# A change to a kernel

A Trainium2 kernel in Tile for eight cores. Each change is traced through the code before it is run; then its result is given, and at the end why.

## The reference

~~~python
import math
import jax, jax.numpy as jnp
from jax import lax
import numpy as np
D_MODEL = 1024
BATCH = 1
SEQ = 512
DEPTH = 2
N_META = 16
EXPAND = 2
D_INNER = EXPAND * D_MODEL
GLA_HEADS = 4
GLA_DK = D_INNER // 2
GLA_DV = D_INNER
GLA_HK = GLA_DK // GLA_HEADS
GLA_HV = GLA_DV // GLA_HEADS
GLA_RANK = 16
GLA_TAU = 16.0
GLA_CHUNK = 64
GLA_PROJ = 2 * GLA_DK + GLA_DV + D_INNER + GLA_RANK
DIFF_HEAD_DIM = 128
DIFF_HEADS = D_INNER // (2 * DIFF_HEAD_DIM)
DIFF_PROJ = 4 * D_INNER
DIFF_QBLOCK = 128
REL_BUCKETS = 32
REL_MAX_EXACT = 16
REL_MAX_DIST = 128
EPS = 1e-6
N_GLA = (DEPTH + 1) // 2
N_DIFF = DEPTH // 2
kernel_name = "hybrid_gla_diffattn_meta_trunk"
def rmsnorm(x, g):
    xf = x.astype(jnp.float32)
    y = xf * lax.rsqrt(jnp.mean(xf * xf, axis=-1, keepdims=True) + EPS)
    return (y * g.astype(jnp.float32)).astype(x.dtype)
def head_rms(o):
    return o * lax.rsqrt(jnp.mean(o * o, axis=-1, keepdims=True) + EPS)
def gla_chunk(S, inp):
    q, k, v, lg = inp
    c = q.shape[2]
    b = jnp.cumsum(lg, axis=2)
    causal = jnp.tril(jnp.ones((c, c), dtype=bool))
    rel = b[:, :, :, None, :] - b[:, :, None, :, :]
    decay = jnp.exp(jnp.where(causal[:, :, None], rel, -jnp.inf))
    attn = jnp.einsum('bhid,bhjd,bhijd->bhij', q, k, decay)
    o = (jnp.einsum('bhij,bhjv->bhiv', attn, v)
         + jnp.einsum('bhid,bhdv->bhiv', q * jnp.exp(b), S))
    b_last = b[:, :, -1:, :]
    S_new = (jnp.exp(b_last[:, :, 0, :])[..., None] * S
             + jnp.einsum('bhjd,bhjv->bhdv', k * jnp.exp(b_last - b), v))
    return S_new, o
def gla_branch(xn, w_in, w_gate_up, b_gate, gnorm, w_out):
    B, L, _ = xn.shape
    f32 = jnp.float32
    proj = xn @ w_in
    q, k, v, z, g_lr = jnp.split(
        proj, [GLA_DK, 2 * GLA_DK, 2 * GLA_DK + GLA_DV, 2 * GLA_DK + GLA_DV + D_INNER], axis=-1)
    lg = jax.nn.log_sigmoid((g_lr @ w_gate_up + b_gate).astype(f32)) / GLA_TAU
    def heads(t, hd):
        return t.astype(f32).reshape(B, L, GLA_HEADS, hd).transpose(0, 2, 1, 3)
    q = heads(q, GLA_HK) * (GLA_HK ** -0.5)
    k, lg, v = heads(k, GLA_HK), heads(lg, GLA_HK), heads(v, GLA_HV)
    S0 = jnp.zeros((B, GLA_HEADS, GLA_HK, GLA_HV), f32)
    S1, o_meta = gla_chunk(S0, (q[:, :, :N_META], k[:, :, :N_META],
                                v[:, :, :N_META], lg[:, :, :N_META]))
    n_chunks = (L - N_META) // GLA_CHUNK
    def chunks(t):
        t = t[:, :, N_META:]
        return jnp.moveaxis(t.reshape(B, GLA_HEADS, n_chunks, GLA_CHUNK, t.shape[-1]), 2, 0)
    _, o_real = lax.scan(gla_chunk, S1, (chunks(q), chunks(k), chunks(v), chunks(lg)))
    o_real = jnp.moveaxis(o_real, 0, 2).reshape(B, GLA_HEADS, L - N_META, GLA_HV)
    o = jnp.concatenate([o_meta, o_real], axis=2)
    o = head_rms(o.transpose(0, 2, 1, 3)).reshape(B, L, D_INNER) * gnorm.astype(f32)
    y = jax.nn.silu(z.astype(f32)) * o
    return (y.astype(xn.dtype) @ w_out)
def t5_bucket(n):
    nf = jnp.maximum(n, 1).astype(jnp.float32)
    large = REL_MAX_EXACT + (jnp.log(nf / REL_MAX_EXACT)
                             / math.log(REL_MAX_DIST / REL_MAX_EXACT)
                             * (REL_BUCKETS - REL_MAX_EXACT)).astype(jnp.int32)
    large = jnp.minimum(large, REL_BUCKETS - 1)
    return jnp.where(n < REL_MAX_EXACT, n, large)
def diff_branch(xn, w_in, lam_vecs, gnorm, w_out, rel_table, lambda_init):
    B, L, _ = xn.shape
    H, d = DIFF_HEADS, DIFF_HEAD_DIM
    f32 = jnp.float32
    proj = xn @ w_in
    q, k, v, z = jnp.split(proj, 4, axis=-1)
    lv = lam_vecs.astype(f32)
    lam = jnp.exp(jnp.sum(lv[0] * lv[1])) - jnp.exp(jnp.sum(lv[2] * lv[3])) + lambda_init
    n_blocks = -(-L // DIFF_QBLOCK)
    Lp = n_blocks * DIFF_QBLOCK
    pad = ((0, 0), (0, Lp - L), (0, 0))
    q = jnp.pad(q.astype(f32), pad).reshape(B, n_blocks, DIFF_QBLOCK, H, 2, d)
    q_blocks = q.transpose(1, 0, 3, 4, 2, 5)
    kh = jnp.pad(k.astype(f32), pad).reshape(B, Lp, H, 2, d).transpose(0, 2, 3, 1, 4)
    vh = jnp.pad(v.astype(f32), pad).reshape(B, Lp, H, 2 * d).transpose(0, 2, 1, 3)
    table = rel_table.astype(f32)
    kpos = jnp.arange(Lp, dtype=jnp.int32)
    scale = d ** -0.5
    def block(args):
        qb, start = args
        qpos = start + jnp.arange(DIFF_QBLOCK, dtype=jnp.int32)
        dist = qpos[:, None] - kpos[None, :]
        bias = jnp.moveaxis(table[t5_bucket(jnp.maximum(dist, 0))], -1, 0)
        s = jnp.einsum('bhpqd,bhpkd->bhpqk', qb, kh) * scale + bias[None, :, None]
        s = jnp.where(dist >= 0, s, -jnp.inf)
        p = jax.nn.softmax(s, axis=-1)
        a = p[:, :, 0] - lam * p[:, :, 1]
        return jnp.einsum('bhqk,bhkv->bhqv', a, vh)
    starts = jnp.arange(n_blocks, dtype=jnp.int32) * DIFF_QBLOCK
    o = lax.map(block, (q_blocks, starts))
    o = o.transpose(1, 0, 3, 2, 4).reshape(B, Lp, H, 2 * d)[:, :L]
    o = head_rms(o) * gnorm.astype(f32) * (1.0 - lambda_init)
    y = jax.nn.silu(z.astype(f32)) * o.reshape(B, L, D_INNER)
    return (y.astype(xn.dtype) @ w_out)
def setup_float32(seed: int = 0) -> dict:
    key = jax.random.key(0)
    ks = jax.random.split(key, 16)
    nrm = jax.random.normal
    f32 = jnp.float32
    return {
        "x": nrm(ks[0], (BATCH, SEQ, D_MODEL), f32),
        "meta": nrm(ks[1], (N_META, D_MODEL), f32),
        "g_norm": 1.0 + 0.02 * nrm(ks[2], (DEPTH, D_MODEL), f32),
        "gla_w_in": nrm(ks[3], (N_GLA, D_MODEL, GLA_PROJ), f32) * D_MODEL ** -0.5,
        "gla_w_gate_up": nrm(ks[4], (N_GLA, GLA_RANK, GLA_DK), f32) * GLA_RANK ** -0.5,
        "gla_b_gate": 0.1 * nrm(ks[5], (N_GLA, GLA_DK), f32),
        "gla_gnorm": 1.0 + 0.02 * nrm(ks[6], (N_GLA, D_INNER), f32),
        "gla_w_out": nrm(ks[7], (N_GLA, D_INNER, D_MODEL), f32) * D_INNER ** -0.5,
        "diff_w_in": nrm(ks[8], (N_DIFF, D_MODEL, DIFF_PROJ), f32) * D_MODEL ** -0.5,
        "diff_lam": 0.1 * nrm(ks[9], (N_DIFF, 4, DIFF_HEAD_DIM), f32),
        "diff_gnorm": 1.0 + 0.02 * nrm(ks[10], (N_DIFF, 2 * DIFF_HEAD_DIM), f32),
        "diff_w_out": nrm(ks[11], (N_DIFF, D_INNER, D_MODEL), f32) * D_INNER ** -0.5,
        "rel_bias": 0.5 * nrm(ks[12], (REL_BUCKETS, DIFF_HEADS), f32),
        "g_final": 1.0 + 0.02 * nrm(ks[13], (D_MODEL,), f32),
    }
def reference_float32(x, meta, g_norm, gla_w_in, gla_w_gate_up, gla_b_gate, gla_gnorm, gla_w_out,
              diff_w_in, diff_lam, diff_gnorm, diff_w_out, rel_bias, g_final):
    B = x.shape[0]
    h = jnp.concatenate([jnp.broadcast_to(meta.astype(x.dtype)[None], (B, N_META, D_MODEL)), x], axis=1)
    gi = 0
    di = 0
    for i in range(DEPTH):
        hn = rmsnorm(h, g_norm[i])
        if i % 2 == 0:
            y = gla_branch(hn, gla_w_in[gi], gla_w_gate_up[gi], gla_b_gate[gi],
                           gla_gnorm[gi], gla_w_out[gi])
            gi += 1
        else:
            lambda_init = 0.8 - 0.6 * math.exp(-0.3 * i)
            y = diff_branch(hn, diff_w_in[di], diff_lam[di], diff_gnorm[di], diff_w_out[di],
                            rel_bias, lambda_init)
            di += 1
        h = h + y.astype(h.dtype)
    return rmsnorm(h[:, N_META:], g_final)
_drawn_inputs = setup_float32
def setup_float32(seed=0):
    import zlib
    import numpy as np
    out = dict(_drawn_inputs(seed))
    spreads = {}
    factors = {'gla_gnorm': 4.768, 'diff_gnorm': 8.0, 'g_final': 2.746}
    for name, (base, spread) in spreads.items():
        noise = np.random.default_rng([zlib.crc32(name.encode()), seed]).standard_normal(out[name].shape)
        drawn = base * np.exp(spread * noise) if base else spread * noise
        out[name] = __import__('jax').numpy.asarray(drawn.astype(out[name].dtype))
    for name, factor in factors.items():
        out[name] = (out[name] * factor).astype(out[name].dtype)
    return out
def setup_inputs():
    return {k: jnp.asarray(v).astype(jnp.bfloat16) for k, v in setup_float32(0).items()}
def reference(**inputs):
    out = reference_float32(**{k: v.astype(jnp.float32) for k, v in inputs.items()})
    return jax.tree.map(lambda v: v.astype(jnp.bfloat16), out)
~~~

## The kernel

This version passes the check below. Parts that the changes do not touch are left out, as marked.

~~~python
import math
import numpy as np
import ml_dtypes
from concourse import mybir
import concourse.bass as bass
from concourse.replica_groups import get_cc_xor_peer_info
AF = mybir.ActivationFunctionType
OP = mybir.AluOpType
AX = mybir.AxisListType
BF = mybir.dt.bfloat16
F32 = mybir.dt.float32
U16 = mybir.dt.uint16
L = 528
TN = [16, 128, 128, 128, 128]
TO = [0, 16, 144, 272, 400]
NT = 5
LEV = [64, 32, 16, 8, 4, 2, 1]
EPS = 1e-6
# ... lines 19 to 26 stand in the diff
NEG = -30000.0
def input_shard_spec():
    return {
        "gla_w_gate_up": (None, None, ALLC),
        "gla_b_gate": (None, ALLC),
        "gla_gnorm": (None, ALLC),
        "gla_w_out": (None, ALLC, None),
        "diff_w_out": (None, ALLC, None),
        "rel_bias": (None, ALLC),
    }
def _bucket(n):
    n = np.asarray(n, np.int32)
    nf = np.maximum(n, 1).astype(np.float32)
    large = 16 + (np.log(nf / np.float32(16)) / np.float32(math.log(8.0)) * np.float32(16)).astype(np.int32)
    return np.where(n < 16, n, np.minimum(large, 31))
def _decay_masks():
    w = np.zeros((128, 9, 128), np.float32)
    tp = np.arange(128)[:, None]
    t = np.arange(128)[None, :]
    w[:, 0] = tp <= t
    for n, s in enumerate(LEV):
        mid = (t // (2 * s)) * 2 * s + s
        w[:, 1 + n] = np.where(t >= mid, (tp >= mid) & (tp <= t), (tp > t) & (tp < mid))
    w[:, 8] = tp > t
# ... lines 51 to 58 left out
def _consts():
    p = np.arange(128)[:, None]
    c = np.arange(128)[None, :]
    ident = (p == c).astype(np.float32)
# ... lines 63 to 66 left out
    small = np.concatenate([ident, ones, sel, sel4], axis=1)
    big = np.concatenate([_decay_masks(), _merge_masks()], axis=1)
# ... lines 69 to 73 left out
    eme = np.zeros((8, 128, 18), np.float32)
    for r in range(8):
        for k in range(16):
            eme[r, 16 * r + k, k] = 1
        for k in range(2):
            eme[r, 2 * r + k, 16 + k] = 1
    x = np.arange(383)
    dist = 255 - x
    oh = np.zeros((33, 383), np.float32)
    b = _bucket(np.maximum(dist, 0))
    for i in range(383):
        if dist[i] >= 0:
            oh[b[i], i] += 1
            oh[31, i] -= 1
        else:
            oh[32, i] = NEG
    bf = ml_dtypes.bfloat16
    return small.astype(bf), big.astype(bf), f32c.astype(bf), eme.astype(bf), oh.astype(bf)
class Graph:
    HOP = {"P": 0.17, "A": 0.19, "V": 0.17, "D": 0.0}
# ... lines 94 to 99 left out
    ORDERED = ("E", "uq", "uk", "ps", "ms", "p", "dd", "aT")
    def buf(self, key, cls):
        if key not in self.cls:
            self.cls[key] = cls
            self.order.setdefault(cls, []).append(key)
    def add(self, eng, cost, fn, r=(), w=(), pre=0.0, lat=0.0):
        n = dict(id=len(self.nodes), eng=eng, cost=cost, fn=fn, pre=pre, lat=lat, r=list(r), w=list(w), bias=self.bias, succ=[])
# ... lines 107 to 117 left out
    def wants(self, n):
        ks = [k for k in n["w"] if k in self.cls]
        if n["eng"] == "P":
            for s in n["succ"]:
                ks += [k for k in self.nodes[s]["w"] if k in self.cls and k not in ks and self.cls[k] != "bank"]
        return ks
    def run(self, B):
        N = self.nodes
# ... lines 126 to 128 left out
        for n in N:
            for k in set(n["r"]) | set(n["w"]):
                if k in self.cls:
                    uses.setdefault(k, set()).add(n["id"])
        free_t = {"P": 0.0, "A": 0.0, "V": 0.0, "D": 0.0}
        done, left, plan, seen = {}, set(range(len(N))), [], {}
        while left:
            cand = []
            for i in left:
# ... lines 138 to 144 left out
                for k in n["r"]:
                    t = max(t, self.ext.get(k, 0.0))
                    if self.cls.get(k) == "bank" and k in seen and seen[k][0] != n["eng"]:
# ... lines 148 to 163 left out
            assert cand, "no buffer left: " + str({c: len(v) for c, v in self.caps.items() if not v}) + str([k for k in B if k in self.cls and self.cls[k] == "bank" and uses[k]])
            t0 = min(c[0] for c in cand)
            e = N[min(cand)[2]]["eng"]
            t, _, i = min((c for c in cand if N[c[2]]["eng"] == e and c[0] <= t0 + 0.05), key=lambda c: c[1])
# ... lines 168 to 179 left out
            for k in n["r"]:
                if self.cls.get(k) == "bank":
# ... lines 182 to 191 left out
def _pe(*ns):
    return sum(max(0.03, n / 1850.0) for n in ns)
def _act(n):
    return 0.06 + n / 1200.0
def _dve(n, rate=1):
    return 0.07 + n / (960.0 * rate)
def kernel(tc, ins, outs):
    nc = tc.nc
    V, S, P, T, SY = nc.vector, nc.scalar, nc.gpsimd, nc.tensor, nc.sync
# ... lines 201 to 210 left out
    B = {}
# ... lines 212 to 215 left out
    with pool_cm as sb, ps_cm as psp:
        def pool(cls, n, shape, dt):
            g.pool(cls, [sb.tile(shape, dt, name=f"{cls}_{i}") for i in range(n)])
        g.pool("bank", [psp.tile([128, 512], F32, name=f"bank{i}") for i in range(8)])
# ... lines 220 to 237 left out
        pool("dd", 2, [128, 256], BF)
        pool("aT", 2, [128, 640], BF)
        pool("ob", 2, [32, 1024], BF)
        pool("st", 48, [128, 8], F32)
        small = sb.tile([128, 274], BF, name="small")
        ident = small[:, 0:128]
        ones = small[:, 128:256]
        sel = small[:, 256:272]
        sel4 = small[:, 272:274]
        big = sb.tile([128, 9 * 128 + 7 * 64], BF, name="big")
        Wd = big[:, 0:1152].rearrange("p (l t) -> p l t", l=9)
        mmask = big[:, 1152:1600]
        f32c = sb.tile([128, 144], BF, name="f32c")
        eme = sb.tile([128, 18], BF, name="eme")
        vecs = sb.tile([16, 128], BF, name="vecs")
        vecb = sb.tile([12, 128], BF, name="vecb")
# ... lines 254 to 256 left out
        xr = [sb.tile([n, 1024], BF, name=f"xr{i}") for i, n in enumerate(TN)]
        xT = sb.tile([128, 8, L], BF, name="xT")
        wvg = sb.tile([128, 8, 272], BF, name="wvg")
        W = {k: sb.tile([128, 8, 256], BF, name=k) for k in ("wz", "wq1", "wk1", "wv1", "wz1")}
        W["wq"] = sb.tile([128, 8, 128], BF, name="wq")
        W["wk"] = sb.tile([128, 8, 128], BF, name="wk")
        warm = sb.tile([128, 512], BF, name="warm")
        wup = sb.tile([128, 128], BF, name="wup")
        wo = sb.tile([128, 2, 1024], BF, name="wo")
        wo1 = sb.tile([128, 2, 1024], BF, name="wo1")
        lamv = sb.tile([128, 4, 128], BF, name="lamv")
        relb = sb.tile([33, 1], BF, name="relb")
        relw = sb.tile([33, 128], BF, name="relw")
        oh = sb.tile([33, 383], BF, name="oh")
# ... lines 271 to 280 left out
        kc = {i: sb.tile([128, TO[i - 1]], BF, name=f"kc{i}") for i in (2, 3, 4)}
# ... lines 282 to 285 left out
        lam = sb.tile([128, 1], F32, name="lam")
# ... lines 287 to 293 left out
        def load(key, dst, src_, nbytes):
            SY.dma_start(out=dst, in_=src_)
            issue[0] += 0.38
            clock[0] = max(clock[0], issue[0] + 0.2) + max(nbytes / 332e3, 0.02)
            g.ext[key] = max(g.ext.get(key, 0.0), clock[0] + 0.95)
        S.dma_start(out=vecs[0:16, :], in_=ins["g_norm"][:, :].rearrange("l (k p) -> (l k) p", p=128))
        pid_t = P.partition_id()
        P.dma_start(out=wvg[:, :, 0:256], in_=ins["gla_w_in"][0, :, bass.ds(pid_t * 256 + 2048, 256)].rearrange(
            "(k p) c -> p k c", p=128))
        S.preload_act_table_set("natural_log_exp_and_others")
        S.dma_start(out=vecb[0:2, :], in_=ins["gla_gnorm"][0, :].rearrange("(k p) -> k p", p=128))
        S.dma_start(out=vecb[2:4, :], in_=ins["diff_gnorm"][0, :].rearrange("(k p) -> k p", p=128))
        S.dma_start(out=vecb[4:12, :], in_=ins["g_final"][:].rearrange("(k p) -> k p", p=128))
        g.ext["vecs"], g.ext["vecb"], g.ext["wv"] = 3.0, 5.3, 7.2
        P.memset(wup[:], 0.0)
        load("xr1", xr[1][:], ins["x"][0, 0:128, :], 262144)
        load("xr0", xr[0][:], ins["meta"][:, :], 32768)
        load("small", small[:], d_small[:, :], 70000)
        load("xr2", xr[2][:], ins["x"][0, 128:256, :], 262144)
        win = ins["gla_w_in"]
        win1 = ins["diff_w_in"]
        load("wv", wvg[:, :, 256:272], win[0, :, 6144:6160].rearrange("(k p) c -> p k c", p=128), 150000)
        load("xr3", xr[3][:], ins["x"][0, 256:384, :], 262144)
        pid = SY.partition_id()
        issue[0] += 1.6
# ... lines 319 to 327 stand in the diff
        load("big", big[:], d_big[:, :], 409600)
        load("wo", wo[:], ins["gla_w_out"][0, :, :].rearrange("(k p) c -> p k c", p=128), 524288)
        load("f32c", f32c[:], d_f32[:, :], 36864)
        load("eme", eme[:], d_eme[bass.ds(pid, 1), :, :].rearrange("o p c -> (o p) c"), 4608)
        wload("wk1", win1, bass.ds(pid * 256 + 2048, 256))
        wload("wv1", win1, bass.ds(pid * 256 + 4096, 256))
        load("relb", relb[0:32, :], ins["rel_bias"][:, :], 64)
        load("oh", oh[:], d_oh[:, :], 25000)
        wload("wq1", win1, bass.ds(pid * 256, 256))
        wload("wz1", win1, bass.ds(pid * 256 + 6144, 256))
        load("wo1", wo1[:], ins["diff_w_out"][0, :, :].rearrange("(k p) c -> p k c", p=128), 524288)
        load("lamv", lamv[:], ins["diff_lam"][0, :, :].unsqueeze(0).to_broadcast([128, 4, 128]), 131072)
        g.ext.update(ARRIVE)
        V.memset(epst[:], EPS)
        P.memset(relb[32:33, :], 1.0)
        V.memset(warm[:], 0.0)
        P.memset(glr[:], 0.0)
        P.memset(glr[0:17, :], 1.0)
        P.memset(vt[0][:], 0.0)
        P.memset(v1[0][:], 0.0)
        for c in range(2):
            P.memset(g.caps["aT"][c][1][:, 0:128], 0.0)
        for c in range(3):
# ... lines 351 to 353 left out
        def bk(key, dt=F32):
            b = B[key][:]
            return b if dt == F32 else b.bitcast(BF)
        def node(eng, cost, fn, r=(), w=(), pre=0.0, lat=0.0, **cls):
            for k, c in cls.items():
                g.buf(w[int(k[1:])], c)
            g.add(eng, cost, fn, r, w, pre, lat)
        def rms(key, src_key, src_fn, n, np_, w):
            def f1():
                S.activation(B[key][0:np_, 0:w] if w <= 8 else B[key][0:np_, 0:w], src_fn(), AF.Ln, scale=1.0 / n,
                             bias=epst[0:np_, :])
                S.activation(B[key][0:np_, 0:w], B[key][0:np_, 0:w], AF.Exp, scale=-0.5)
            node("A", 0.28, f1, [src_key], [key], b0="st32" if w > 8 else "st")
        pool("st32", 4, [128, 32], F32)
        def silu(pfx, src_key, dsts, src_fn, w, mul, wkey):
            k = pfx + "sg"
            t = lambda: B[k][:, 0:w]
            node("V", _dve(w), lambda: V.tensor_scalar(t(), src_fn(), -40.0, None, OP.max), [src_key], [k], b0="sg")
            prev = [k]
            for j, kw in enumerate((dict(scale=-1.0), dict(bias=1.0), dict(scale=-1.0))):
                kj = f"{k}{j}"
                node("A", _act(w), lambda kw=kw, j=j: S.activation(t(), t(), AF.Ln if j == 1 else AF.Exp, **kw),
                     [k, prev[-1]], [kj])
                prev.append(kj)
            node("V", _dve(w) + 0.07 * (len(dsts) - 1), lambda: mul(t()), [k, prev[-1], src_key, "gg"], [wkey])
        for key, src_, a, b in (("vp", vecs, 0, 16), ("vq", vecb, 16, 28)):
            node("P", 0.05, lambda key=key, src_=src_, m=b - a: T.transpose(bk(key, BF)[:, 0:m], src_[:, :], ident[0:m, 0:m]),
                 ["small", "vecs" if a == 0 else "vecb"], [key], b0="bank")
            node("V", 0.1, lambda key=key, a=a, b=b: V.tensor_copy(vT[:, a:b], bk(key, BF)[:, 0:b - a]), [key],
                 ["vT" if a == 0 else "vU"])
        node("V", 0.08, lambda: V.tensor_scalar(gg[:], vT[:, 18:20], 1.0 - LAMBDA_INIT, None, OP.mult), ["vU"], ["gg"])
        CH = [(0, 144, (0, 1)), (144, 128, (2,)), (272, 128, (3,)), (400, 128, (4,))]
        def norm_x(i):
            n = TN[i]
            tl = f"{i}"
            def a():
                S.activation(B["junk" + tl][0:n, :], xr[i][:], AF.Square, accum_out=B["ssq" + tl][0:n, 0:1])
            def av():
                V.scalar_tensor_tensor(out=B["junk" + tl][0:n, :], in0=xr[i][:], scalar=1.0, in1=xr[i][:], op0=OP.mult,
                                       op1=OP.mult, accum_out=B["ssq" + tl][0:n, 0:1])
            on_v = i == 0
            node("V" if on_v else "A", 1.2 if on_v else 1.05, av if on_v else a, ["xr" + tl], ["ssq" + tl, "junk" + tl],
                 b0="st", b1="junk")
            rms("r0" + tl, "ssq" + tl, lambda: B["ssq" + tl][0:n, 0:1], 1024, n, 1)
            node("V", 0.45, lambda: V.tensor_scalar(B["xn" + tl][0:n, :], xr[i][:], B["r0" + tl][0:n, 0:1], None, OP.mult),
                 ["xr" + tl, "r0" + tl], ["xn" + tl], b0="xn")
            for nm, ks in (("pt", range(6)), ("pu", (6, 7))):
                def b(nm=nm, ks=ks):
                    for j, k in enumerate(ks):
                        T.transpose(bk(nm + tl, BF)[:, j * 128:j * 128 + n], B["xn" + tl][0:n, k * 128:(k + 1) * 128],
                                    ident[0:n, 0:n])
                node("P", _pe(*[n] * len(ks)), b, ["small", "xn" + tl], [nm + tl], b0="bank")
            def c():
                V.tensor_tensor(out=xT[:, 0:6, TO[i]:TO[i] + n],
                                in0=bk("pt" + tl, BF).rearrange("p (k t) -> p k t", k=8)[:, 0:6, 0:n],
                                in1=g0T[:, 0:6].unsqueeze(2).to_broadcast([128, 6, n]), op=OP.mult)
            node("V", _dve(6 * n), c, ["pt" + tl, "vT"], ["xT" + tl])
            def d():
                for j, k in enumerate((6, 7)):
                    S.mul(xT[:, k, TO[i]:TO[i] + n], bk("pu" + tl, BF)[:, j * 128:j * 128 + n], g0T[:, k:k + 1])
            node("A", 2 * _act(n), d, ["pu" + tl, "vT"], ["xT" + tl])
        def proj_v(i):
            n = TN[i]
            key = f"pv{i}"
            def a():
                if i == 0:
                    for d in range(2):
                        for k in range(8):
                            T.matmul(bk(key)[:, 288 + d * n:288 + (d + 1) * n], lhsT=wvg[:, k, d * 128:(d + 1) * 128],
                                     rhs=xT[:, k, 0:n], start=k == 0, stop=k == 7)
                c0 = 256 if i == 0 else 0
                for k in range(8):
                    T.matmul(bk(key)[0:n, c0:272], lhsT=xT[:, k, TO[i]:TO[i] + n], rhs=wvg[:, k, c0:272],
                             start=k == 0, stop=k == 7)
            node("P", 0.72 if i == 0 else _pe(*[272] * 8), a, ["wv", f"xT{i}"], [key], b0="bank")
            node("A", _act(16), lambda: S.copy(B[f"gt{i}"][0:n, 0:16], bk(key)[0:n, 256:272]), [key], [f"gt{i}"], b0="gt")
            node("P", 0.07, lambda: T.transpose(bk(f"gu{i}", BF)[:, 0:n], B[f"gt{i}"][0:n, :], ident[0:n, 0:n]),
                 [f"gt{i}", "small"], [f"gu{i}"], b0="bank")
            node("V", _dve(n), lambda: V.tensor_copy(glr[0:16, TO[i]:TO[i] + n], bk(f"gu{i}", BF)[0:16, 0:n]), [f"gu{i}"],
# ... lines 433 to 435 left out
            else:
                node("A", _act(256), lambda: S.copy(vt[i][0:n, :], bk(key)[0:n, 0:256]), [key], [f"vt{i}"])
        def meta_v(dst, src_, r, w):
            node("A", _act(32), lambda: S.copy(B[w + "m"][:], src_()), r, [w + "m"], b0="mv")
            def a():
                for d in range(2):
                    T.transpose(bk(w + "n", BF)[0:16, d * 128:(d + 1) * 128], B[w + "m"][:, d * 16:(d + 1) * 16], ident)
            node("P", 0.14, a, [w + "m", "small"], [w + "n"], b0="bank")
            node("A", _act(256), lambda: S.copy(dst[0:16, :], bk(w + "n", BF)[0:16, 0:256]), [w + "n"], [w])
        def gates(i):
            n = TN[i]
            key, ka = f"gx{i}", f"ab{i}"
            node("P", _pe(128), lambda: T.matmul(bk(key)[0:n, 0:128], lhsT=glr[:, TO[i]:TO[i] + n], rhs=wup[:],
                                                 start=True, stop=True), [f"glr{i}", "wup"], [key], b0="bank")
            ab = lambda: B[ka][0:n, :]
            node("A", _act(128), lambda: S.activation(ab(), bk(key)[0:n, 0:128], AF.Abs), [key], [ka], b0="ab")
            node("A", _act(128), lambda: S.activation(ab(), ab(), AF.Exp, scale=-1.0), [ka], [ka + "e"])
            node("A", _act(128), lambda: S.activation(ab(), ab(), AF.Ln, bias=1.0), [ka, ka + "e"], [ka + "l"])
            node("V", _dve(128), lambda: V.scalar_tensor_tensor(
                out=lg[i][0:n, :], in0=bk(key)[0:n, 0:128], scalar=0.0, in1=ab(), op0=OP.min, op1=OP.subtract),
                [key, ka, ka + "l"], [f"lg{i}"])
        def proj_qk(c):
            o, wd, ts = CH[c]
            for nm in ("q", "k"):
                key = f"p{nm}{c}"
                def a(nm=nm, key=key):
                    for k in range(8):
                        T.matmul(bk(key)[:, 0:wd], lhsT=W["w" + nm][:, k, :], rhs=xT[:, k, o:o + wd], start=k == 0,
                                 stop=k == 7)
                node("P", _pe(*[wd] * 8), a, ["w" + nm] + [f"xT{i}" for i in ts], [key], b0="bank")
            node("A", _act(wd), lambda: S.mul(qT[:, o:o + wd], bk(f"pq{c}")[:, 0:wd], 1.0 / 16.0), [f"pq{c}"], [f"q{c}"])
            node("V", _dve(wd), lambda: V.tensor_copy(kT[:, o:o + wd], bk(f"pk{c}")[:, 0:wd]), [f"pk{c}"], [f"k{c}"])
        def proj2(key, w, c):
            o, wd, ts = CH[c]
            def a():
                for d in range(2):
                    for k in range(8):
                        T.matmul(bk(key)[:, d * wd:(d + 1) * wd], lhsT=W[w][:, k, d * 128:(d + 1) * 128],
                                 rhs=xT[:, k, o:o + wd], start=k == 0, stop=k == 7)
            node("P", _pe(*[wd] * 16), a, [w] + [f"xT{i}" for i in ts], [key], b0="bank")
            return o, wd, lambda: bk(key)[:, 0:2 * wd].rearrange("p (d t) -> p d t", d=2)
        def proj_z(c):
            key = f"pz{c}"
            o, wd, src_ = proj2(key, "wz", c)
            def mul(t):
                for d in range(2):
                    V.scalar_tensor_tensor(out=sT[:, d, o:o + wd], in0=t[:, d * wd:(d + 1) * wd],
                                           scalar=vT[:, 16 + d:17 + d], in1=bk(key)[:, d * wd:(d + 1) * wd],
                                           op0=OP.mult, op1=OP.mult)
# ... lines 485 to 489 left out
        def decay(i):
            n = TN[i]
            for a0, a1 in ((0, 4), (4, 8), (8, 9)):
                key = f"pd{i}{a0}"
                w = (a1 - a0) * n
                node("P", _pe(w), lambda a0=a0, a1=a1, key=key, w=w: T.matmul(
                    bk(key)[:, 0:w], lhsT=lg[i][0:n, :], rhs=Wd[0:n, a0:a1, 0:n], start=True, stop=True),
                    [f"lg{i}", "big"], [key], b0="bank")
                node("A", _act(w), lambda a0=a0, a1=a1, key=key, w=w: S.activation(
                    Ev(i)[:, a0:a1, :], bk(key)[:, 0:w].rearrange("p (l t) -> p l t", l=a1 - a0),
                    AF.Exp, scale=1.0 / 16.0), [key], [f"E{i}", f"E{i}_{a0}"], b0="E")
        def scale_qk(i):
            n = TN[i]
            o = TO[i]
            c = chunk(i)
            for key, U, a0, src_, dep in ((f"uq{i}", UQ, 0, qT, f"q{c}"), (f"uk{i}", UK, 1, kT, f"k{c}")):
                node("V", _dve(8 * n, 2), lambda U=U, a0=a0, src_=src_: V.tensor_tensor(
                    out=U(i), in0=Ev(i)[:, a0:a0 + 8, :], in1=src_[:, o:o + n].unsqueeze(1).to_broadcast([128, 8, n]),
                    op=OP.mult), [f"E{i}", f"E{i}_0", f"E{i}_4", f"E{i}_8", dep], [key], b0=key[:2])
            if 0 < i < 4:
                node("V", 0.08, lambda: V.tensor_copy(tot[i][:], Ev(i)[:, 0, n - 1:n]), [f"E{i}", f"E{i}_0"], [f"tot{i}"])
# ... lines 511 to 518 left out
        def gram(i):
# ... lines 520 to 530 left out
            node("V", _dve(n), lambda: V.tensor_tensor(out=ps(0, n), in0=bk(kd)[0:n, 0:n],
                                                       in1=ident[0:n, 0:n], op=OP.mult), [kd], [kp], b0="ps")
# ... lines 533 to 557 left out
            def x():
                src_ = B[kp][0:n, 0:w]
                for arm in tc.SwitchCoreId([mybir.EngineType.Pool], n=128):
                    peer = get_cc_xor_peer_info(arm.logical, 1)
                    cc.remote_dma(PR[i][:], src_, remote_sem=cs[18 + i], pid=peer.peer_pid, routing_id=peer.peer_routing_id,
# ... lines 563 to 566 left out
            node("V", _dve(w, 2), lambda: V.tensor_tensor(out=B[f"ms{i}"][0:n, 0:w], in0=B[kp][0:n, 0:w], in1=PR[i][:],
                                                         op=OP.add), [kp, f"PR{i}"], [f"ms{i}"], b0="ms")
# ... lines 569 to 590 left out
        def out_proj(i, layer, ko, skey, w, wkey, dst, sem):
# ... lines 592 to 597 left out
            node("A", _act(2 * n), lambda: S.activation(t3("osq" + q), o3(), AF.Square), [ko], ["osq" + q], b0="y")
            node("V", _dve(2 * n), lambda: V.tensor_tensor(out=t3("y" + q), in0=o3(), in1=s_[:, :, o:o + n], op=OP.mult),
                 [ko, skey], ["y" + q], b0="y")
            def b():
                for c in range(2):
                    T.matmul(bk("sq" + q)[0:n, 0:1], lhsT=t3("osq" + q)[:, c], rhs=ones[:, 0:1], start=c == 0, stop=c == 1)
            node("P", 0.1, b, ["osq" + q], ["sq" + q], b0="bank")
            pb = lambda: B["Pb" + q]
            if layer == 0:
                def e():
                    V.tensor_copy(pb()[0:n, 1024:1025], bk("sq" + q)[0:n, 0:1])
                    V.tensor_tensor(out=pb()[0:n, 1025:1026], in0=bk("sq" + q)[0:n, 0:1], in1=pb()[0:n, 1024:1025],
                                    op=OP.subtract)
# ... lines 611 to 615 left out
            for hf in range(2):
                key = f"pw{q}{hf}"
                def d(hf=hf, key=key):
                    for c in range(2):
                        T.matmul(bk(key)[0:n, :], lhsT=t3("y" + q)[:, c], rhs=w[:, c, hf * 512:(hf + 1) * 512],
                                 start=c == 0, stop=c == 1)
                node("P", _pe(512, 512), d, ["y" + q, wkey], [key], b0="bank")
                dst_ = lambda hf=hf: pb()[0:n, hf * 512:(hf + 1) * 512]
                src_ = lambda key=key: bk(key)[0:n, :]
                if layer == 0:
                    fn = (lambda dst_=dst_, src_=src_: S.copy(dst_(), src_())) if hf == 0 else \
                         (lambda dst_=dst_, src_=src_: V.tensor_copy(dst_(), src_()))
                else:
                    fn = (lambda dst_=dst_, src_=src_: S.mul(dst_(), src_(), B["r3" + q][0:n, 0:1])) if hf == 0 else \
                         (lambda dst_=dst_, src_=src_: V.tensor_scalar(dst_(), src_(), B["r3" + q][0:n, 0:1], None, OP.mult))
                node("A" if hf == 0 else "V", _act(512) if hf == 0 else _dve(512), fn, [key] + rk, ["Pb" + q], b0="Pb")
            def x():
                inc = cc.remote_dma_broadcast_einops(dst[:], pb()[0:n, 0:1026 - 2 * layer], remote_sem=cs[sem],
                                                     rearrange="R (S t) f -> S (R t) f")
                cc.wait_inc(cs[sem], inc, acquire=[dst[:]])
            node("D", 0.73 if n == 128 else 0.1, x, ["Pb" + q], [("R" if layer == 0 else "RR") + str(i)], pre=0.55, lat=0.3)
        def post(i):
# ... lines 638 to 642 left out
            em = eme[:, 0:16] if n == 128 else eme[0:16, 16:18]
            def a():
                for c in range(2):
                    T.matmul(bk("qs" + t)[0:n, 0:1], lhsT=fpm, rhs=R[i][:, 1024 + c:1025 + c], start=c == 0, stop=c == 1)
            node("P", 0.1, a, ["R" + t, "f32c"], ["qs" + t], b0="bank")
            rms("r1" + t, "qs" + t, lambda: bk("qs" + t)[0:n, 0:1], 512, n, 1)
            node("V", 0.09, lambda: V.tensor_scalar(B["sr" + t][0:n, 0:m], sl, B["r1" + t][0:n, 0:1], None, OP.mult),
                 ["r1" + t], ["sr" + t], b0="sr")
            h3 = lambda: bk("ph" + t)[:, 0:8 * m].rearrange("p (k t) -> p k t", k=8)
            def b():
                for k in range(8):
                    T.matmul(bk("ph" + t)[:, k * m:(k + 1) * m], lhsT=xr[i][:, k * 128:(k + 1) * 128], rhs=em,
                             start=True, stop=False)
                    T.matmul(bk("ph" + t)[:, k * m:(k + 1) * m], lhsT=R[i][:, k * 128:(k + 1) * 128],
                             rhs=B["sr" + t][0:n, 0:m], start=False, stop=True)
            node("P", 0.5, b, ["sr" + t, "eme", "R" + t], ["ph" + t], b0="bank")
            node("A", _act(8 * m), lambda: S.activation(B["hs" + t][:, :, 0:m], h3(), AF.Square), ["ph" + t], ["hs" + t],
                 b0="hs")
            node("V", _dve(8 * m), lambda: V.tensor_tensor(
                out=B["hg" + t][:, :, 0:m], in0=h3(), in1=g1T.unsqueeze(2).to_broadcast([128, 8, m]), op=OP.mult),
                ["ph" + t], ["hg" + t], b0="hg")
            tail_norm(m, t, "hs" + t, "hg" + t, True)
            def x():
                inc = cc.remote_dma_broadcast_einops(x1T[i][:].rearrange("p (r f) -> p r f", r=8), B["hn" + t][:, 0:8 * m],
                                                     remote_sem=cs[5 + i], repeat="R p f -> S p R f")
                cc.wait_inc(cs[5 + i], inc, acquire=[x1T[i][:]])
            node("D", 0.73 if n == 128 else 0.1, x, ["hn" + t], ["x1T" + t], pre=0.55, lat=0.3)
            if i:
                node("A", _act(8 * m), lambda: S.copy(h1T[:, :, (i - 1) * 16:i * 16], h3()), ["ph" + t], ["h1T" + t])
        def tail_norm(m, t, ks, kg, tk):
            def c():
                for k in range(8):
                    T.matmul(bk("p2" + t)[:, 0:m], lhsT=ones, rhs=B[ks][:, k, 0:m], start=k == 0, stop=k == 7)
            node("P", 0.25, c, [ks], ["p2" + t], b0="bank")
# ... lines 677 to 679 left out
            node("V", _dve(8 * m), lambda: V.tensor_tensor(
                out=dst(), in0=B[kg][:, :, 0:m],
                in1=B["r2" + t][:, 0:m].unsqueeze(1).to_broadcast([128, 8, m]), op=OP.mult),
                ["r2" + t, kg], ["hn" + t], b0="hn")
        def prep():
            node("V", 0.6, lambda: V.tensor_tensor(
                out=B["lp"][:, 0:256].rearrange("p (a b) -> p a b", a=2), in0=lamv[:, 0:4:2, :], in1=lamv[:, 1:4:2, :],
                op=OP.mult), ["lamv"], ["lp"], b0="sg")
            node("V", 0.35, lambda: V.tensor_reduce(
                out=B["ls"][:, 0:2], in_=B["lp"][:, 0:256].rearrange("p (a b) -> p a b", a=2), axis=AX.X, op=OP.add),
                ["lp"], ["ls"], b0="st")
            node("A", 0.1, lambda: S.activation(B["ls"][:, 0:2], B["ls"][:, 0:2], AF.Exp), ["ls"], ["lse"])
            def f():
                V.tensor_tensor(out=lam[:], in0=B["ls"][:, 1:2], in1=B["ls"][:, 0:1], op=OP.subtract)
                V.tensor_scalar(lam[:], lam[:], -LAMBDA_INIT, None, OP.add)
            node("V", 0.16, f, ["ls", "lse"], ["lam"])
            node("V", 0.1, lambda: V.tensor_copy(relw[:], relb[:].to_broadcast([33, 128])), ["relb"], ["relw"])
            node("P", 0.2, lambda: T.matmul(bk("pbias")[:, 0:383], lhsT=relw[:], rhs=oh[:], start=True, stop=True),
                 ["relw", "oh"], ["pbias"], b0="bank")
            node("A", _act(383), lambda: S.copy(bhi[:], bk("pbias")[:, 0:383]), ["pbias"], ["bhi"])
# ... lines 700 to 704 left out
        def proj1(i):
            n = TN[i]
            o = TO[i]
# ... lines 708 to 710 left out
            def qkz(nm):
                def a():
                    for c in range(2):
                        for k in range(8):
                            T.matmul(bk(nm + "b" + t)[:, c * n:(c + 1) * n], lhsT=W["w" + nm + "1"][:, k, c * 128:(c + 1) * 128],
                                     rhs=xk[k], start=k == 0, stop=k == 7)
                node("P", _pe(*[n] * 16), a, ["x1T" + t, "w" + nm + "1"], [nm + "b" + t], b0="bank")
            qkz("k")
            node("A", _act(2 * n), lambda: S.copy(k1T[:, :, o:o + n], two("kb" + t)), ["kb" + t], ["k1" + t])
            if i:
                qkz("q")
                node("V", _dve(2 * n), lambda: V.tensor_scalar(q1T[:, :, o:o + n], two("qb" + t), scale, None, OP.mult),
                     ["qb" + t], ["q1" + t])
            def v():
                if i == 0:
                    for d in range(2):
                        for k in range(8):
                            T.matmul(bk("vb" + t)[:, d * n:(d + 1) * n], lhsT=W["wv1"][:, k, d * 128:(d + 1) * 128],
                                     rhs=xk[k], start=k == 0, stop=k == 7)
                    return
                for k in range(8):
                    T.matmul(bk("vb" + t)[0:n, 0:256], lhsT=xk[k], rhs=W["wv1"][:, k, :], start=k == 0, stop=k == 7)
            node("P", 0.48 if i == 0 else _pe(*[256] * 8), v, ["x1T" + t, "wv1"], ["vb" + t], b0="bank")
            if i == 0:
                meta_v(v1[0], lambda: bk("vb0")[:, 0:32], ["vb0"], "v10")
            else:
                node("A", _act(256), lambda: S.copy(v1[i][0:n, :], bk("vb" + t)[0:n, 0:256]), ["vb" + t], ["v1" + t])
            if i:
                qkz("z")
                def mul(tt):
                    for c in range(2):
                        V.scalar_tensor_tensor(out=s1T[:, c, o:o + n], in0=tt[:, c * n:(c + 1) * n], scalar=gg[:, c:c + 1],
                                               in1=bk("zb" + t)[:, c * n:(c + 1) * n], op0=OP.mult, op1=OP.mult)
                silu("z" + t, "zb" + t, [0, 1], lambda: bk("zb" + t)[:, 0:2 * n], 2 * n, mul, "s1" + t)
        def scores(i):
            n = 128
            o = TO[i]
            nk = o + n
            t = f"{i}"
            segs = [(0, min(nk, 512))] + ([(512, nk)] if nk > 512 else [])
            for j in range(2):
                st = f"st{i}{j}"
                sk = [f"sc{i}{j}{si}" for si in range(len(segs))]
                for si, (a, b) in enumerate(segs):
                    ba = max(a, o - 128, 0)
                    c0 = ba - (o - 128)
                    def f(si=si, a=a, b=b, ba=ba, c0=c0, j=j, sk=sk):
                        sp = bk(sk[si])
                        T.matmul(sp[:, 0:b - a], lhsT=q1T[:, j, o:o + n], rhs=k1T[:, j, a:b], start=True, stop=False)
                        T.matmul(sp[:, ba - a:b - a], lhsT=ident, rhs=bm[:, c0:c0 + b - ba], start=False, stop=True)
                    node("P", _pe(b - a, b - ba), f, ["q1" + t, "bm"] + [f"k1{J}" for J in range(i + 1)], [sk[si]], b0="bank")
                    node("V", _dve(b - a), lambda si=si, a=a, b=b, st=st, sk=sk: V.tensor_reduce(
                        out=B[st][:, si:si + 1], in_=bk(sk[si])[:, 0:b - a], axis=AX.X, op=OP.max, negate=True),
                        [sk[si]], [st], b0="st")
                if len(segs) > 1:
                    node("V", 0.08, lambda st=st: V.tensor_tensor(
                        out=B[st][:, 0:1], in0=B[st][:, 0:1], in1=B[st][:, 1:2], op=OP.min), [st], [st + "m"])
                else:
                    g.writers[st + "m"] = g.writers[st]
                for si, (a, b) in enumerate(segs):
                    node("A", _act(b - a), lambda si=si, a=a, b=b, st=st, sk=sk, j=j: S.activation(
                        B[f"pr{i}{j}"][:, a:b], bk(sk[si])[:, 0:b - a], AF.Exp, bias=B[st][:, 0:1],
# ... lines 773 to 778 stand in the diff
                    if j:
# ... lines 780 to 786 stand in the diff
            nb = i + 1
            grp = [(0, min(nb, 4))] + ([(4, nb)] if nb > 4 else [])
            for gi, (a, b) in enumerate(grp):
                key = f"at{i}{gi}"
                def f(a=a, b=b, key=key):
                    for J in range(a, b):
                        nj = 128
# ... lines 794 to 808 stand in the diff
                    for J in range(nb):
                        nj = 128
                        T.matmul(bk(ko)[:, c * n:(c + 1) * n], lhsT=v1[J][0:nj, c * 128:(c + 1) * 128],
                                 rhs=B["aT" + t][0:nj, J * n:(J + 1) * n], start=J == 0, stop=J == i)
            node("P", _pe(*[n] * (2 * nb)), av, ["aT" + t] + [f"v1{J}" for J in range(nb)], [ko], b0="bank")
            out_proj(i, 1, ko, "s1" + t, wo1, "wo1", R2[i], 9 + i)
        def final(u, tiles):
            m = 16 * len(tiles)
            t = f"f{u}"
            for e, i in enumerate(tiles):
                def a(i=i, e=e):
                    for k in range(8):
                        T.matmul(bk("ph" + t)[:, k * m + e * 16:k * m + e * 16 + 16], lhsT=R2[i][:, k * 128:(k + 1) * 128],
                                 rhs=sel, start=True, stop=True)
                node("P", 0.25, a, [f"RR{i}"], ["ph" + t], b0="bank")
            h0 = (tiles[0] - 1) * 16
            kt = lambda x: x.rearrange("p (k t) -> p k t", k=8)
            node("V", _dve(8 * m), lambda: V.tensor_tensor(
                out=B["h2" + t][:, :, 0:m], in0=kt(bk("ph" + t)[:, 0:8 * m]), in1=h1T[:, :, h0:h0 + m], op=OP.add),
                ["ph" + t] + [f"h1T{i}" for i in tiles], ["h2" + t], b0="h2")
            node("A", _act(8 * m), lambda: S.activation(B["hs" + t][:, :, 0:m], B["h2" + t][:, :, 0:m], AF.Square),
                 ["h2" + t], ["hs" + t], b0="hs")
            node("V", _dve(8 * m), lambda: V.tensor_tensor(
                out=kt(B["hn" + t][:, 0:8 * m]), in0=B["h2" + t][:, :, 0:m],
                in1=gfT.unsqueeze(2).to_broadcast([128, 8, m]), op=OP.mult), ["h2" + t], ["hn" + t], b0="hn")
            def c():
                for k in range(8):
                    T.matmul(bk("p2" + t)[0:m, 0:1], lhsT=B["hs" + t][:, k, 0:m], rhs=ones[:, 0:1], start=k == 0, stop=k == 7)
            node("P", 0.25, c, ["hs" + t], ["p2" + t], b0="bank")
            rms("r2" + t, "p2" + t, lambda: bk("p2" + t)[0:m, 0:1], 1024, m, 1)
            for q in range(2):
                def b(q=q):
                    for k in range(4):
                        kk = q * 4 + k
                        T.transpose(bk(f"po{t}{q}", BF)[0:m, k * 128:(k + 1) * 128], B["hn" + t][:, kk * m:(kk + 1) * m], ident)
                node("P", 0.3, b, ["hn" + t], [f"po{t}{q}"], b0="bank")
                dst = lambda q=q: B["ob" + t][0:m, q * 512:(q + 1) * 512]
                src_ = lambda q=q: bk(f"po{t}{q}", BF)[0:m, 0:512]
                if q == 0:
                    node("A", _act(512), lambda: S.mul(dst(0), src_(0), B["r2" + t][0:m, 0:1]),
                         [f"po{t}0", "r2" + t], ["ob" + t], b0="ob")
                else:
                    node("V", _dve(512), lambda: V.tensor_scalar(dst(1), src_(1), B["r2" + t][0:m, 0:1], None, OP.mult),
                         [f"po{t}1", "r2" + t], ["ob" + t], b0="ob")
            for e, i in enumerate(tiles):
                def x(e=e, i=i):
                    inc = cc.remote_dma_broadcast_einops(og[i][:], B["ob" + t][e * 16:e * 16 + 16, :], remote_sem=cs[13 + i],
                                                         repeat="R t f -> S (R t) f")
                    cc.wait_inc(cs[13 + i], inc, acquire=[og[i][:]])
                node("D", 0.73, x, ["ob" + t], [f"og{i}"], pre=0.55, lat=0.3)
                node("D", 0.8, lambda i=i: SY.dma_start(out=out[0, TO[i] - 16:TO[i] + 112, :], in_=og[i][:]), [f"og{i}"],
# ... lines 860 to 869 left out
                proj_z(chunk(i))
        g.bias = 0.0
        prep()
        for i in ALL:
            g.bias = BIAS0[i]
            decay(i)
            scale_qk(i)
            gram(i)
            gla_out(i)
            post(i)
        for i in ALL:
            g.bias = BIAS1[i]
            proj1(i)
        for i in REAL:
            g.bias = BIAS1[i]
            scores(i)
            attend(i)
        for u, tiles in enumerate(((1, 2), (3,), (4,))):
            g.bias = BIASF[u]
            final(u, tiles)
        ET = mybir.EngineType
        cc_cm = tc.collective(
            replica_groups=G8, sems=23,
# ... lines 893 to 898 stand in the diff
~~~

## The check

Each version is built for the chip and then run in the instruction-level simulator with its race detector on. The run must end, and the outputs must be finite and agree with the reference within bounds. A version can fail by a data race, a semaphore race, a deadlock, NaN or inf, wrong values, a read of memory that it has not written, or a refusal by the build. The simulator fills memory that was never written with NaN and refuses most reads of bytes that still belong to an earlier tile. Tile gives a tile its slot at its first write; tiles of one tag take their slots in the order in which the code first writes them, while other ready work may be reordered; a deadlock over slots is found when the kernel is built. The race detector takes semaphore waits and drains, with what follows from them, as order. Queue order serves between TensorE's matmuls and transposes, except in the row-tile case below; on another engine it does not order a compute instruction's write after an earlier compute instruction's read, whatever the distance. It also counts as data races, when nothing orders them, two engines on one PSUM bank and 32-partition quadrant, reads included; two matmuls from different row tiles of one tiling mode into one bank and quadrant; and two Pool instructions in which different Q7 cores both read or both write the same 16 partitions, the cores being counted from each operand's start partition. A wait on an engine's compute instruction covers its earlier compute instructions. Most reads of SBUF or PSUM bytes last written under another tensor's name are refused, padding included.

## Change 1, to the kernel above

~~~diff
--- before.py
+++ after.py
@@ -19,8 +19,8 @@
 BIAS0 = [12.0, 12.0, 8.0, 4.0, 0.0]
 BIAS1 = [4.0, 4.0, 3.0, 1.5, 0.0]
 BIASF = [0.0, 0.0, 0.0]
-ARRIVE = dict(xr1=3.1, xr0=3.1, small=3.9, xr2=5.2, vecs=3.1, vecb=5.3, wv=7.2, xr3=8.0, wq=9.4, xr4=10.2, wz=11.8,
-              wk=13.3, wup=13.4, big=14.5, wo=16.1, f32c=16.3, eme=16.3, wk1=17.9, wv1=19.5, relb=19.5, oh=19.6, wq1=21.2,
+ARRIVE = dict(xr1=3.1, xr0=3.1, small=3.9, xr2=5.2, vecs=3.1, vecb=5.3, wv=7.2, xr3=8.0, wz=9.6, xr4=10.4, wq=11.9,
+              wk=13.4, wup=13.5, big=14.6, wo=16.1, f32c=16.3, eme=16.3, wk1=17.9, wv1=19.5, relb=19.5, oh=19.6, wq1=21.2,
               wz1=22.8, wo1=24.4, lamv=24.8)
 LAMBDA_INIT = 0.8 - 0.6 * math.exp(-0.3 * 1)
 ALLC = ("core_a", "core_b", "hbm")
@@ -319,9 +319,9 @@
         def wload(k, src_, off):
             w = W[k][:]
             load(k, w, src_[0, :, off].rearrange("(k p) c -> p k c", p=128), 2048 * w.shape[2])
+        wload("wz", win, bass.ds(pid * 256 + 4096, 256))
+        load("xr4", xr[4][:], ins["x"][0, 384:512, :], 262144)
         wload("wq", win, bass.ds(pid * 128, 128))
-        load("xr4", xr[4][:], ins["x"][0, 384:512, :], 262144)
-        wload("wz", win, bass.ds(pid * 256 + 4096, 256))
         wload("wk", win, bass.ds(pid * 128 + 1024, 128))
         load("wup", wup[0:16, :], ins["gla_w_gate_up"][0, :, :], 4096)
         load("wup", wup[16:17, :], ins["gla_b_gate"][0:1, :], 256)
@@ -773,6 +773,11 @@
                         accum_out=B[st][:, 4 + si:5 + si]), [sk[si], st, st + "m"], [f"pr{i}{j}", st + "x"], b0="p")
                 def rec(st=st, j=j):
                     s = B[st]
+                    if i < 4:
+                        V.reciprocal(s[:, 6:7], s[:, 4:5])
+                        if j:
+                            V.tensor_scalar(B[f"pr{i}1"][:, 0:nk], B[f"pr{i}1"][:, 0:nk], s[:, 6:7], lam[:], OP.mult, OP.mult)
+                        return
                     if len(segs) > 1:
                         V.tensor_tensor(out=s[:, 4:5], in0=s[:, 4:5], in1=s[:, 5:6], op=OP.add)
                     V.reciprocal(s[:, 6:7], s[:, 4:5])
@@ -780,7 +785,16 @@
                         V.tensor_scalar(B[f"dd{i}"][:, 128:256], ident, s[:, 6:7], lam[:], OP.mult, OP.mult)
                     else:
                         V.tensor_scalar(B[f"dd{i}"][:, 0:128], ident, s[:, 6:7], None, OP.mult)
-                node("V", 0.3, rec, [st, st + "x"] + (["lam"] if j else []), [f"dd{i}"], b0="dd")
+                if i < 4:
+                    node("V", 0.1 + (_dve(nk, 4) if j else 0.0), rec, [st, st + "x", f"pr{i}{j}"] + (["lam"] if j else []),
+                         [f"rc{i}{j}"])
+                else:
+                    node("V", 0.3, rec, [st, st + "x"] + (["lam"] if j else []), [f"dd{i}"], b0="dd")
+            if i < 4:
+                node("V", _dve(nk), lambda: V.scalar_tensor_tensor(
+                    out=B[f"pr{i}0"][:, 0:nk], in0=B[f"pr{i}0"][:, 0:nk], scalar=B[f"st{i}0"][:, 6:7],
+                    in1=B[f"pr{i}1"][:, 0:nk], op0=OP.mult, op1=OP.subtract),
+                    [f"rc{i}0", f"rc{i}1", f"pr{i}0", f"pr{i}1", f"st{i}0"], [f"am{i}"])
         def attend(i):
             n = 128
             t = f"{i}"
@@ -794,15 +808,22 @@
                         for j in range(2):
                             T.matmul(bk(key)[0:nj, (J - a) * n:(J - a + 1) * n], lhsT=B[f"pr{i}{j}"][:, TO[J]:TO[J] + nj],
                                      rhs=B[f"dd{i}"][:, j * 128:(j + 1) * 128], start=j == 0, stop=j == 1)
-                node("P", _pe(*[n] * (2 * (b - a))), f, [f"pr{i}0", f"pr{i}1", f"dd{i}"], [key], b0="bank")
+                def f1(a=a, b=b, key=key):
+                    for J in range(a, b):
+                        T.transpose(bk(key, BF)[:, J * n:(J + 1) * n], B[f"pr{i}0"][:, TO[J]:TO[J] + 128], ident)
+                if i < 4:
+                    node("P", _pe(*[n] * (b - a)), f1, [f"pr{i}0", f"am{i}", "small"], [key], b0="bank")
+                else:
+                    node("P", _pe(*[n] * (2 * (b - a))), f, [f"pr{i}0", f"pr{i}1", f"dd{i}"], [key], b0="bank")
+                dt = BF if i < 4 else F32
                 if a == 0:
-                    node("A", _act(n), lambda key=key: S.copy(B["aT" + t][0:16, 0:n], bk(key)[0:16, 0:n]), [key],
+                    node("A", _act(n), lambda key=key: S.copy(B["aT" + t][0:16, 0:n], bk(key, dt)[0:16, 0:n]), [key],
                          ["aT" + t], b0="aT")
                     a = 1
                 a0 = 0 if gi == 0 else 4
                 eng = "V" if gi == 1 or i == 1 else "A"
                 node(eng, _act((b - a) * n), lambda a=a, b=b, key=key, a0=a0, eng=eng: (S.copy if eng == "A" else V.tensor_copy)(
-                    B["aT" + t][:, a * n:b * n], bk(key)[:, (a - a0) * n:(b - a0) * n]), [key], ["aT" + t], b0="aT")
+                    B["aT" + t][:, a * n:b * n], bk(key, dt)[:, (a - a0) * n:(b - a0) * n]), [key], ["aT" + t], b0="aT")
             ko = f"oo{i}"
             def av():
                 for c in range(2):
@@ -893,6 +914,6 @@
             shared_outs=[t[:] for t in R + PR + list(R2.values()) + list(og.values()) + x1T])
         with cc_cm as cc, tc.manual_schedule(engines={ET.PE, ET.Activation, ET.DVE}):
             cs = list(cc.sems)
-            for _ in range(10):
+            for _ in range(8):
                 T.matmul(g.caps["bank"][7][1][:], lhsT=warm[:, 0:128], rhs=warm[:], start=True, stop=True)
             g.run(B)
~~~

### Trace

1. Hunks in order.
 - `ARRIVE`: new estimates for wz, xr4, wq, wk, wup, big. Planner times only.
 - DMA issue order: `wz` moves ahead of `xr4`, `wq` behind it. Destinations and sources are unchanged.
 - `rec` for i < 4: reciprocal into `st` column 6; for j = 1 an in-place scaling of `pr{i}1`. `dd` is not touched.
 - Nodes: keys `rc{i}{j}` and `am{i}`; a new `scalar_tensor_tensor` writes `pr{i}0`.
 - `attend`: `f1` does one PE transpose per key tile into `at{i}{gi}` viewed as BF; both evacuation copies read it as `dt`.
 - Warm-up: 8 matmuls into bank 7 instead of 10.

2. DMA order. Is some load's source or size changed? `wload("wz", win, bass.ds(pid * 256 + 4096, 256))` and `wload("wq", win, bass.ds(pid * 128, 128))` keep their arguments, and both still follow `pid = SY.partition_id()`. Each load has its own tile. The times feed `t = max(t, self.ext.get(k, 0.0))`, a planning estimate. A wrong estimate costs time, and the data wait is Tile's. Parts of `Graph.run` are left out, so whether its buffer assert could fire under the new times cannot be worked out.

3. Warm-up. The 8 matmuls each have `start=True, stop=True` on the same bank, from a `warm` tile filled by `V.memset(warm[:], 0.0)`. Nothing counts them. Closed.

4. Which branch runs? For i = 1, nk = 16 + 128 = 144; i = 2, nk = 272; i = 3, nk = 400; i = 4, nk = 528. `segs` has one entry for i = 1..3 and two for i = 4. So the early `return` in `rec` skips the column 4 + column 5 sum only where column 5 was never written. Column 4 comes from `accum_out=B[st][:, 4 + si:5 + si]` with si = 0. Closed.

5. Operands of the new Vector instructions. `tensor_scalar` takes `s[:, 6:7]` and `lam[:]`: `st` is declared F32 in `pool("st", 48, [128, 8], F32)` and `lam` is F32, so the two pointer scalars share a dtype, as the Trainium skill requires on its VectorE page. The in-place output covers exactly its input, columns 0:nk from the same start, so no half-way shift between the two read ports arises. In the `scalar_tensor_tensor` both tensors are whole-partition tiles starting at partition 0, so the start quadrants agree. Closed.

6. Node order and buffer life. The exp node writes `pr{i}{j}` and `st...x`; `rec` reads `pr{i}{j}`, `st` and the `x` key; `am` reads both `rc` keys and both `pr` keys; `f1` reads `pr{i}0` and `am{i}`. Could `pr{i}1` be recycled before `am` reads it? Uses are gathered from `set(n["r"]) | set(n["w"])`, and `am` lists `pr{i}1` in its reads. `st{i}0` is listed too. `rc` and `am` have no class, so no slot is needed. `dd4` is still declared for i = 4, and the two-slot `dd` pool serves that one key. Closed by the read lists.

7. Transpose. For i = 3, nb = 4 and `grp` is [(0, 4)], so `f1` runs J = 0..3: outputs at BF columns 0:128, 128:256, 256:384, 384:512 of a 1024-column view, inputs at 0:128, 16:144, 144:272, 272:400, all below nk = 400. For i = 1: J = 0 reads 0:128 and J = 1 reads 16:144, with nk = 144. No unwritten column is read. Output runs have 128 two-byte elements starting on 4-byte boundaries, the form in which the Trainium skill's PSUM page has each transposed element land at its own address.

8. Evacuation. `dt` is BF for i < 4 and F32 for i = 4; it depends only on i, so the late-bound lambda sees the right value. J = 0 copies rows 0:16 only, and rows 16:128 of columns 0:128 stay zero from `P.memset(g.caps["aT"][c][1][:, 0:128], 0.0)`. The columns for J = 1 on are at (a − a0)·n = 128, where `f1` wrote them. Bank access stays PE write, then one ACT and one ACT or DVE read, carried by the same key. Closed.

9. Arithmetic. What sign does `lam` hold? `prep` forms `ls` columns exp(lv0·lv1) and exp(lv2·lv3), then `V.tensor_tensor(out=lam[:], in0=B["ls"][:, 1:2], in1=B["ls"][:, 0:1], op=OP.subtract)`: column 1 minus column 0. Then `V.tensor_scalar(lam[:], lam[:], -LAMBDA_INIT, None, OP.add)`. The tile holds −(exp0 − exp1 + λ_init), the negative of the reference's lam. The unchanged i = 4 path agrees: `dd` columns 128:256 are ident · r1 · `lam`, and the two matmuls accumulate, giving p0·r0 − λ·p1·r1.

10. The new path. `pr{i}1` becomes p1 · r1 · (−λ). Then `op0=OP.mult, op1=OP.subtract` with `in1=B[f"pr{i}1"]`. Which way does the subtraction run? `gates` uses the same instruction with `op0=OP.min, op1=OP.subtract` for min(x, 0) − ln(1 + exp(−|x|)), so the result is (in0 op0 scalar) − in1. Thus `pr{i}0` = p0·r0 − (−λ·p1·r1) = p0·r0 + λ·p1·r1. The reference has `a = p[:, :, 0] - lam * p[:, :, 1]`.

11. Could a later step cancel it? `f1` transposes `pr{i}0` alone and `av` multiplies by `v1`; nothing negates the second part by itself. Head normalisation removes scale, not the mixture. Could an unprinted line of `prep` flip `lam`? The i = 4 branch still needs it negative, so one value cannot serve both signs.

12. Size. λ_init = 0.8 − 0.6·0.741 = 0.355, and the exponentials differ from 1 by roughly a tenth, so λ is near 0.36 give or take. The error in the attention weights is 2λ·p1·r1, about 0.7 of a full softmax map. It touches tiles 1 to 3, which are 384 of 512 output rows, and `diff_gnorm` is scaled by 8, so the second layer weighs heavily in the output. Values stay finite: the row sums are at least 1 after max subtraction.

13. Weighing. Loads, slots, banks and transposes close on the printed lines; the unprinted planner is a small remaining doubt. The sign of the subtraction in the new `scalar_tensor_tensor` is certain on every schedule. The forecast is a run that ends with finite outputs far from the reference on the rows of tiles 1 to 3.

Verdict before the run: it gives wrong values (chance of passing: 3 in 100).

### Result

The version gave wrong values.

~~~text
AssertionError: relative error 2.094437e-01 > 2e-2
assert 0.20944373533873986 < 0.02
~~~

## Trying a fix

Steps 9 and 10 found this fault: `lam` holds the negative of the reference's value, so `op1=OP.subtract` in node `am{i}` adds the second map. That is the relative error 0.2094 against the bound 0.02. The repair must add the already negative `pr{i}1`; `lam` itself must stay, since i = 4 uses it.

~~~diff
--- before.py
+++ after.py
@@ -794,5 +794,5 @@
                 node("V", _dve(nk), lambda: V.scalar_tensor_tensor(
                     out=B[f"pr{i}0"][:, 0:nk], in0=B[f"pr{i}0"][:, 0:nk], scalar=B[f"st{i}0"][:, 6:7],
-                    in1=B[f"pr{i}1"][:, 0:nk], op0=OP.mult, op1=OP.subtract),
+                    in1=B[f"pr{i}1"][:, 0:nk], op0=OP.mult, op1=OP.add),
                     [f"rc{i}0", f"rc{i}1", f"pr{i}0", f"pr{i}1", f"st{i}0"], [f"am{i}"])
         def attend(i):
~~~

With `OP.add` the node forms p0·r0 + p1·r1·`lam`, where `lam` is negative, which is the reference's difference and the mixture of the i = 4 path. Operands, nodes, costs and slots stay as in the version that ran to its end, so no new order arises. What remains is a smaller numerical fault hidden under the sign, such as the bf16 rounding of the scaled map and of the difference; it should stay well below 0.02. Chance of passing: 95 in 100.

The patched version passed the check.

The run confirms that the sign alone separated failing from passing: with `OP.add` and every other hunk kept, the outputs come within the bound. The patch cures the fault, adds no order and gives up no part of the change. No hunk was run alone, so none is proven singly, and the patched version was not run on a chip. Another place to mend would be `rec`, giving `pr{i}1` a positive factor for i < 4 and keeping `OP.subtract`; `lam` itself would have to stay, since i = 4 uses it.

## Why change 1 failed

The deciding rule is the code's own sign convention for `lam`, built in `prep`, together with the operand order (in0 op0 scalar) op1 in1 that `gates` also relies on. Before the change the negative sign was consumed once: both parts met in one PSUM accumulation, which can only add. A chip would be harmed as well: the wrong sum is plain arithmetic, independent of timing.

The trace in hindsight. The forecast was right. Steps 9 and 10 decided it, and both hold. Step 11 correctly found no later cancellation, and used the i = 4 branch to rule out an unprinted flip of `lam`. Recounted: nk = 144, 272, 400, 528; tiles 1 to 3 cover 384 of 512 output rows; λ_init = 0.3555. In step 2, "Each load has its own tile" holds for the three moved loads, while `wup` is filled by two loads. Step 2 left open the omitted planner and whether its buffer assert could fire; the result settles that for this version, since the run reached the comparison. The patched version keeps the new load order, the `ARRIVE` times, the transposes, the BF evacuation and the eight warm-up matmuls and passes, so nothing in the simulator speaks against steps 2 to 8.

To carry over. When two terms are combined in a new way, as when an accumulation of two matmuls becomes one elementwise instruction, trace each scalar back to where it is built and check whether its sign is already folded in before accepting an add or a subtract.
